# A change to a kernel

A Trainium2 kernel in raw Bass. Each change is traced through the code before it is run; then its result is given, and at the end why.

## The inputs

From the reference program:

~~~python
D_MODEL = 1024
BATCH = 1
SEQ = 256
DEPTH = 1
HEAD_DIM = 64
A_HEADS = 4
B_HEADS = 4
C_HEADS = 8
C_KV_HEADS = 2
A_W = A_HEADS * HEAD_DIM
B_W = B_HEADS * HEAD_DIM
C_QW = C_HEADS * HEAD_DIM
C_KVW = C_KV_HEADS * HEAD_DIM
N_BRANCH = 3
IN_SIZES = (A_W, A_W, A_W, B_W, B_W, B_W, B_HEADS, C_QW, C_KVW, C_KVW, D_MODEL, D_MODEL, D_MODEL)
IN_COLS = sum(IN_SIZES)
MOBA_BLOCK = 256
MOBA_TOPK = 3
Q_BLOCK = 128
WINDOW = 128
NUM_BUCKETS = 32
MAX_DISTANCE = 4096
D_FF = 2816
CONV_WIDTH = 3
EPS = 1e-6
NEG = -1e30
SCALE = HEAD_DIM ** -0.5
MEM_LEN = 256
D_MIX = D_MODEL
D_RWKV = D_MIX // 2
D_CONV = D_MIX - D_RWKV
RWKV_HEAD = 64
RWKV_HEADS = D_RWKV // RWKV_HEAD
CONV_WIDTH_2 = 31
DECAY_LORA = 64
AAA_LORA = 64
MV_LORA = 32
GATE_LORA = 128
XA_HEADS = 4
XA_HEAD_DIM = D_MODEL // XA_HEADS
D_FF_2 = -(-8 * D_MODEL // (3 * 256)) * 256
RMS_EPS = 1e-6
LN_EPS = 1e-5
GN_EPS = 64e-5
DECAY_SCALE = math.exp(-0.5)
N_RWKV_COLS = 3 * D_RWKV + DECAY_LORA + AAA_LORA + GATE_LORA
def setup_inputs(seed=0):
    out = dict(first_inputs(seed))
    for name, value in second_inputs(seed + 1).items():
        if name != "x":
            out[name + "_2"] = value
    return out
def setup_inputs(seed=0):
    import zlib
    import numpy as np
    out = dict(_drawn_inputs(seed))
    spreads = {}
    factors = {'sinks': 3.041, 'conv_b': 2.691, 'conv_ln_b_2': 4.463, 'k_k_2': 7.708, 'lnx_b_2': 5.841}
    for name, (base, spread) in spreads.items():
        noise = np.random.default_rng([zlib.crc32(name.encode()), seed]).standard_normal(out[name].shape)
        drawn = base * np.exp(spread * noise) if base else spread * noise
        out[name] = __import__('jax').numpy.asarray(drawn.astype(out[name].dtype))
    for name, factor in factors.items():
        out[name] = (out[name] * factor).astype(out[name].dtype)
    return out
~~~

## The kernel

This version passes the check below. Parts that the changes do not touch are left out, as marked.

~~~python
import itertools
import math
from contextlib import ExitStack
import numpy as np
import concourse.bass as bass
from concourse import mybir
F32 = mybir.dt.float32
F32R = mybir.dt.float32r
ALU = mybir.AluOpType
ACT = mybir.ActivationFunctionType
AX = mybir.AxisListType
P = 128
T = 256
TT = T // P
D = 1024
KD = D // P
HD = 64
D_FF = 2816
FT = D_FF // P
PAIRS = FT // 2
# ... lines 21 to 30 left out
RAW = 4
# ... lines 32 to 47 left out
FIRST_UNIT, _n = {}, 0
for _name, _count in STAGE_UNITS:
    FIRST_UNIT[_name] = _n
    _n += _count
UNIT_SIGNAL, _others = {}, 0
for _name, _count in STAGE_UNITS:
    for _i in range(_count):
# ... lines 55 to 60 left out
        if _slab is None:
            _others += 1
            UNIT_SIGNAL[FIRST_UNIT[_name] + _i] = ("out_ready", _others)
        else:
            UNIT_SIGNAL[FIRST_UNIT[_name] + _i] = ("slab_used", FIRST_SLAB[_name] + _slab + 1)
# ... lines 66 to 73 left out
FILL = {"ln1": 0, "merged": 1, "ln2": 2, "mem": 3, "g0": 4, "mixed": 5, "g2": 6, "xa": 7, "g4": 8}
# ... lines 75 to 81 left out
ACCS = {"w_o": 0, "down": 1, "out2": 2, "wo2": 3, "down2": 4}
X_READY = {"w_o": 0, "down": 2, "ln_f": 4, "y1": 6, "y3": 8, "y5": 10}
X_AT = {"w_o": (1, 2), "down": (3, 5), "ln_f": (4, 6), "y1": (7, 8), "y3": (9, 10)}
# ... lines 85 to 104 left out
IN2 = {"lora": 2, "gate": (5, 0), "value": (6, 1), "k": (3, 4), "r": (7, 8), "v": (9, 10)}
# ... lines 106 to 116 left out
def gate_place(i):
    stage = "gates_" + "abc"[i // 4]
    return FIRST_SLAB[stage] + i % 4, FIRST_UNIT[stage] + i % 4
def mem_place(i):
    stage, j = ("mem_a", i) if i < MEM_A else ("mem_b", i - MEM_A) if i < MEM_A + MEM_B else ("mem_c", i - MEM_A - MEM_B)
    return FIRST_SLAB[stage] + j, FIRST_UNIT[stage] + j + (stage == "mem_b" and j >= 2)
# ... lines 123 to 125 left out
SEMAPHORES = (
    "consts_in", "masks_ready", "x_in_0", "x_in_1", "small_in", "bias_rows_out", "bias_in", "row_gain_in", "norm_gain_in", "more_masks", "stat_set", "first_gain", "gain_spread", "first_hi", "first_lo", "mem_in", "y_out",
    "hi_ready", "lo_ready", "slab_used",
    "first_turned", "first_taps", "glu_out",
    "out_ready", "out_freed_0", "out_freed_1", "acc_ready", "acc_half", "half_sum", "half_bias",
    "sumsq_ready", "rms_ready", "xn_ready", "xt_ready", "hT_hi_ready", "hT_lo_ready", "x_ready",
    "dve_step",
    "fb_split", "bias_ps_ready", "bias_row_ready", "fb_ready", "z_ready", "e_ready",
# ... lines 134 to 140 stand in the diff
    "kksq_ready", "kksum_ready", "kkmax_ready", "kkrs_ready", "kkinv_ready", "kkb_ready", "rk_ready", "bonus_ready",
    "feat_ready", "r_scaled", "k_weighted", "tok_ready", "tok_evac", "prod1_ready", "prod1_evac", "pvec_in", "fb_hi", "bonus_evac", "vb_ready",
    "turned_ready", "z_mm", "l_mm", "z_st_ready", "tz_mm", "t_mm", "t_ready", "tt_ready",
    "mv_ready", "mv_evac", "r_mm", "r_evac", "u_mm", "u_evac", "s_mm", "s_ready", "y_mm", "y2_mm", "y2_evac", "ysum_ready",
    "gc_ready", "gsq_ready", "gvar_ready", "grs_ready", "ginv_ready", "gb_ready", "gain_ready", "y_final",
    "xs_ready", "xnegmax", "xprobs", "xnorm", "xpT_ready",
# ... lines 147 to 152 left out
        self.engine, self.semaphore, self.count, self.turn, self.per_turn = engine, semaphore, 0, None, 0
# ... lines 154 to 161 left out
def build(nc, x_in, mem_in, weights, fb_w, pairs_vec, vec_in, rows_in, masks_in, late_in, onehot_in, table_in,
          row_small, lora_in, bias_scratch, out):
    with ExitStack() as ctx:
        def sb(name, shape, dt=F32, where=ctx):
            return where.enter_context(nc.sbuf_tensor(name, shape, dt))
        sems = {name: ctx.enter_context(nc.semaphore(name)) for name in SEMAPHORES}
        raw_in = [ctx.enter_context(nc.semaphore(f"raw_in_{s}")) for s in range(RAW)]
        out_freed = [sems["out_freed_0"], sems["out_freed_1"]]
        ps = ctx.enter_context(nc.psum_tensor("ps", [P, 8, 512], F32))
        whole = ExitStack()
        raw = sb("raw", [P, RAW, SLAB], F32, whole)
        whole.close()
        w_lo = sb("w_lo", [P, RAW, SLAB], F32R)
        w_hi = sb("w_hi", [P, RAW, SLAB], F32R)
# ... lines 176 to 183 stand in the diff
        spare = sb("spare", [P, 512])
        row_gain = sb("row_gain", [P, D])
        pvec = sb("pvec", [P, PAIRS, 16])
        masks = sb("masks", [P, MASK_WIDTH])
        vec = sb("vec", [P, VECS])
        omu = sb("omu", [P, 14])
# ... lines 190 to 220 left out
        ub = sb("ub", [P, 2, 2, 2, T], F32, feed)
# ... lines 222 to 271 left out
        def bank(b):
            return ps[:, b, :]
# ... lines 274 to 278 left out
        def _(sp):
# ... lines 280 to 284 left out
            with sp.Fori(0, turns) as turn:
                for s in range(RAW):
                    sp.wait_ge(sems["slab_used"], turn * RAW + (s + 1))
                    src = weights[bass.ds(turn * RAW + (RAW + s), 1)].rearrange("a p n -> (a p) n")
                    sp.dma_start(raw[:, s, :], src).then_inc(raw_in[s], 16)
            for n in range((turns + 1) * RAW, SLABS):
                sp.wait_ge(sems["slab_used"], n - RAW + 1)
# ... lines 292 to 299 left out
        def _(pool):
# ... lines 301 to 329 left out
            pool.wait_ge(sems["slab_used"], FIRST_SLAB["w_o"])
# ... lines 331 to 337 left out
            pool.wait_ge(sems["g_lo_ready"], PAIRS)
# ... lines 339 to 347 left out
            pool.wait_ge(sems["hT_lo_ready"], KD * FILL["mixed"] + 4)
# ... lines 349 to 354 left out
        def _(act):
# ... lines 356 to 367 left out
            def sumsq(name, src, waits=None, between=None, tiles=range(TT)):
# ... lines 369 to 399 left out
            def unit(u, turn=0):
                signal, count = UNIT_SIGNAL[u]
                act.wait_ge(sems[signal], count + 4 * turn)
                return bank(u % 2)
            def evacuated(u, instruction):
                instruction.then_inc(out_freed[u % 2], 1)
            def wait_unit(u):
                act.wait_ge(out_freed[u % 2], u // 2 + 1)
# ... lines 408 to 492 left out
            for k in range(KD):
                act.wait_ge(sems["merged_ready"], k // 2 + 1)
                A(hT_hi[:, k, :], mg[:, k, :], ACT.Copy).then_inc(sems["hT_hi_ready"], 1)
# ... lines 496 to 503 left out
            def g_high(f, p, turn=0):
                act.wait_ge(sems["prod_ready"], PAIRS * f + p + 1 + 2 * turn)
                A(gT_hi[:, bass.ds(2 * p + 4 * turn, 2), :], ub[:, p % 2, 1, :, :],
                  ACT.Copy).then_inc(sems["g_hi_ready"], 1)
            def up_pair(p, turn=0):
                n, u = FIRST_SLAB["up"] + 2 * p, FIRST_UNIT["up"] + 2 * p
                for s in range(2):
# ... lines 511 to 515 left out
                    if s == 0 and p >= 2:
                        act.wait_ge(sems["g_lo_ready"], p - 1 + 2 * turn)
                    for c in range(2):
                        col = 4 * (2 * s + c)
                        A(ub[:, p % 2, s, c, :], src[:, c * T:(c + 1) * T], ACT.Identity,
                          bias=pvec[:, bass.ds(p + 2 * turn, 1), col + 3], scale=pvec[:, bass.ds(p + 2 * turn, 1), col + 2])\
                            .then_inc(sems["base_ready"], 1)
# ... lines 523 to 527 left out
                else:
                    act.wait_ge(out_freed[u % 2], u // 2 + 1 + 2 * turn)
                A(ub[:, p % 2, 0, :, :], ub[:, p % 2, 0, :, :], ACT.Silu).then_inc(sems["silu_ready"], 1)
# ... lines 531 to 575 left out
            def conv_out():
                act.wait_ge(sems["conv_mm"], 1)
                for i in range(4):
                    A(partial[:, i, :], bank(4 + i), ACT.Copy).then_inc(sems["conv_evac"], 1)
# ... lines 580 to 625 left out
                    A(rwide("P"), rwide("P"), ACT.Exp, scale=-DECAY_SCALE).then_inc(sems["decay_ready"], 1)
# ... lines 627 to 682 left out
            for t in range(4):
                A(hT_hi[:, t, :], cacc[:, t, :], ACT.Copy).then_inc(sems["hT_hi_ready"], 1)
            act.wait_ge(sems["gc_ready"], 1)
            for half in range(2):
                A(rwide("tmp")[:, half * 512:half * 512 + 512], bank(2 + half), ACT.Square).then_inc(sems["gsq_ready"], 1)
            act.wait_ge(sems["gvar_ready"], 1)
            A(rs[:, :], bank(FIRST_UNIT["mem_c"] % 2)[:, 0:T], ACT.Sqrt, scale=1.0 / HD, bias=m("gn_eps"))\
                .then_inc(sems["grs_ready"], 1)
            def acc_tile(name):
                return lambda t: (act.wait_ge(sems["acc_ready"], ACCS[name] + 1) if t == 0 else
                                  act.wait_ge(sems["slab_used"], ACC_END[name]))
            memory_until("gc")
            for t in range(4):
                act.wait_ge(sems["y_final"], t // 2 + 1)
                A(hT_hi[:, 4 + t, :], rt("kk", t), ACT.Copy).then_inc(sems["hT_hi_ready"], 1)
            splits(FIRST_SLAB["out2"] + 3)
            splits(FIRST_SLAB["mem_c"])
            root_table(1)
            sumsq("y1", lambda t: banks(4 + 2 * t, 2), acc_tile("out2"))
# ... lines 702 to 705 left out
            n0, u0, n_w = FIRST_SLAB["wq"], FIRST_UNIT["wq"], FIRST_SLAB["wo2"]
            def sumsq_acc(name, stage, t):
                sumsq(name, lambda t: banks(4 + 2 * t, 2), acc_tile(stage), tiles=(t,))
            def queries(h):
                evacuated(u0 + h, A(q2T[:, 2 * h:2 * h + 2, :].rearrange("p a n -> p (a n)"), unit(u0 + h), ACT.Copy,
# ... lines 711 to 717 left out
            def cross_transposed(h):
# ... lines 719 to 721 left out
                A(xpT[:, h % 2, :, :].rearrange("p a n -> p (a n)"), bank(CROSS_TURNED[h]), ACT.Copy)\
                    .then_inc(sems["xpT_evac"], 1)
            def cross_high(h):
                act.wait_ge(sems["xpv_ready"], h + 1)
                for j in range(2):
                    A(hT_hi[:, 2 * h + j, :], ps[:, CROSS_OUT[h], j * T:(j + 1) * T], ACT.Copy)\
# ... lines 728 to 733 left out
            for h in range(2):
# ... lines 735 to 738 left out
                if h == 0:
                    act.wait_ge(sems["slab_used"], n0 + 4)
# ... lines 741 to 748 left out
            splits(FIRST_SLAB["gu2"] - 1)
            root_table(0)
            sumsq_acc("y3", "wo2", 0)
            splits(FIRST_SLAB["gu2"])
            sumsq_tile("g4", "y3", 0)
            sumsq_acc("y3", "wo2", 1)
            fill_tile("g4", 0)
            sumsq_tile("g4", "y3", 1)
            fill_tile("g4", 1)
# ... lines 758 to 777 stand in the diff
                gu_pair(p)
            with act.Fori(0, (PAIRS - 3) // 2) as turn:
                gu_pair(3, turn)
                gu_pair(4, turn)
            next_slab[0] = FIRST_SLAB["down2"] + 1 + AHEAD
            gu_high(PAIRS - 1)
# ... lines 784 to 787 left out
            A(tok[:, 1, 0, :], bank(6), ACT.Square, accum_out=stat[:, 40:41]).then_inc(sems["half_sum"], 1)
            act.wait_ge(sems["slab_used"], ACC_END["down2"])
            col = 4 * STATS["y5"] + 1
            A(tok[:, 1, 1, :], bank(7), ACT.Square, accum_out=stat[:, col:col + 1]).then_inc(sems["sumsq_ready"], 1)
# ... lines 792 to 796 left out
        def _(dve):
# ... lines 798 to 812 left out
            def unit(u, turn=0):
                signal, count = UNIT_SIGNAL[u]
                dve.wait_ge(sems[signal], count + 4 * turn)
                return bank(u % 2)
            def evacuated(u, instruction):
                instruction.then_inc(out_freed[u % 2], 1)
            def wait_unit(u, turn=0):
                dve.wait_ge(out_freed[u % 2], u // 2 + 1 + 2 * turn)
# ... lines 821 to 840 left out
            def fill_part(name, t, half, place):
                dve.wait_ge(sems["hT_hi_ready"], KD * FILL[name] + 2 * place + 2)
                ks, cols = slice(4 * half, 4 * half + 4), slice(t * P, (t + 1) * P)
                V.tensor_tensor(hT_lo[:, ks, cols], bank(transposed_half(t, half)).rearrange("p (k n) -> p k n", k=4),
                                hT_hi[:, ks, cols].bitcast(F32), ALU.subtract).then_inc(sems["hT_lo_ready"], 2)
# ... lines 846 to 902 left out
            def maxima(g):
                kind, _ = HEAD_GROUPS[g]
                dve.wait_ge(sems["scores_freed"], 2 * g + 2)
                both = ast[:, 56:88].rearrange("p (q h) -> p q h", q=TT)[:, :, 4 * g:4 * g + 4]
# ... lines 907 to 918 left out
                V.tensor_scalar(neg, both, -1.0, None, ALU.mult).then_inc(sems["negmax_ready"], 1)
# ... lines 920 to 945 left out
            V.tensor_tensor_scan(out=forget[:, 3, :], data0=m("ones_all")[0:4, 0:1].broadcast_to([4, T]), data1=forget[:, 2, :],
                                 initial=0.0, op0=ALU.mult, op1=ALU.add).then_inc(sems["cum_row_ready"], 1)
# ... lines 948 to 972 left out
            def gated(branch, q):
                u = FIRST_UNIT["proj_" + "abc"[branch]] + q
                gate = sig[:, 8 * branch + 2 * q:8 * branch + 2 * q + 2, :].rearrange("p a n -> p (a n)")
# ... lines 976 to 979 left out
            def merged(branch, q):
                part = mg[:, 2 * q:2 * q + 2, :].rearrange("p a n -> p (a n)")
                wait_unit(FIRST_UNIT["proj_" + "abc"[branch]] + q)
# ... lines 983 to 1019 left out
            def add_acc(name, tiles=range(TT)):
                for t in tiles:
                    if t == 0:
                        dve.wait_ge(sems["acc_ready"], ACCS[name] + 1)
                    else:
                        dve.wait_ge(sems["slab_used"], ACC_END[name])
                    V.tensor_tensor(x[:, t, :], x[:, t, :], banks(4 + 2 * t, 2), ALU.add).then_inc(sems["x_ready"], 1)
# ... lines 1027 to 1036 left out
            def g_low(f, p, turn=0):
                dve.wait_ge(sems["g_hi_ready"], PAIRS * f + p + 1 + 2 * turn)
                src = bank(6).rearrange("p (a n) -> p a n", a=2) if f and p == 0 else ub[:, p % 2, 1, :, :]
                V.tensor_tensor(gT_lo[:, bass.ds(2 * p + 4 * turn, 2), :], src,
                                gT_hi[:, bass.ds(2 * p + 4 * turn, 2), :].bitcast(F32), ALU.subtract)\
                    .then_inc(sems["g_lo_ready"], 1)
            def up_pair(p, turn=0):
                n, u = FIRST_SLAB["up"] + 2 * p, FIRST_UNIT["up"] + 2 * p
                for s in range(2):
# ... lines 1046 to 1050 left out
                    dve.wait_ge(sems["base_ready"], 4 * p + 2 * s + 2 + 8 * turn)
# ... lines 1052 to 1074 left out
                dve.wait_ge(sems["silu_ready"], p + 1 + 2 * turn)
                V.tensor_tensor(ub[:, p % 2, 1, :, :], ub[:, p % 2, 0, :, :], ub[:, p % 2, 1, :, :], ALU.mult)\
                    .then_inc(sems["prod_ready"], 1)
# ... lines 1078 to 1142 left out
            for i in range(11):
# ... lines 1144 to 1149 left out
                if i in IN2["value"]:
# ... lines 1151 to 1153 left out
                    gate = rwide("tmp")[:, half * 512:half * 512 + 512]
                    dst = gate if i == 1 else glu[:, 2 * half:2 * half + 2, TAPS - 1:]
                    if i != 1:
                        gate, src = (a.rearrange("p (a n) -> p a n", a=2) for a in (gate, src))
# ... lines 1158 to 1169 left out
                        do(V.tensor_tensor_scan(out=rt("P", t), data0=m("scan"), data1=rt("w", t), initial=0.0,
                                                op0=ALU.mult, op1=ALU.add))
# ... lines 1172 to 1189 left out
                    do(V.tensor_copy(pc[:, :, :], r4("P")[:, :, CHUNK - 1:T:CHUNK]))
# ... lines 1191 to 1267 left out
            for c in range(CHUNKS):
# ... lines 1269 to 1272 left out
                for e in range(2):
                    turned = turned_rows(c, e)
# ... lines 1275 to 1317 left out
            V.tensor_tensor(rwide("w"), rwide("w"), banks(6, 2), ALU.add).then_inc(sems["ysum_ready"], 1)
# ... lines 1319 to 1330 left out
            for half in range(2):
# ... lines 1332 to 1334 left out
                do(V.tensor_tensor(rwide("kk")[:, span], rwide("kk")[:, span], bank(2 + half), ALU.mult))
                settle()
                dve.wait_ge(sems["vb_ready"], 1)
                V.tensor_tensor(rwide("kk")[:, span], rwide("kk")[:, span], rwide("v")[:, span], ALU.add)\
                    .then_inc(sems["y_final"], 1)
            for t in range(4):
                dve.wait_ge(sems["y_final"], t // 2 + 1)
                fill_low(FILL["mixed"], 4 + t, rt("kk", t))
            splits(n_o + 2)
            def add_normed(name, gain, between=None, parts=1, tiles=range(TT)):
                dve.wait_ge(sems["row_gain_in"], 16 * (gain + 1))
                for t in tiles:
                    dve.wait_ge(sems["sumsq_ready"], STAT_AT[name, t])
                    do(V.tensor_tensor(xn[:, t, :], banks(4 + 2 * t, 2), row_gain[:, :], ALU.mult))
                    if t and between:
                        between()
                    inverse = inverse_rms(name, t)
                    for part in range(parts):
                        cols = slice(part * D // parts, (part + 1) * D // parts)
                        V.scalar_tensor_tensor(out=x[:, t, cols], in0=xn[:, t, cols], scalar=inverse, in1=x[:, t, cols],
                                               op0=ALU.mult, op1=ALU.add).then_inc(sems["x_ready"], 1)
# ... lines 1356 to 1360 left out
            n0, n_w = FIRST_SLAB["wq"], FIRST_SLAB["wo2"]
            splits(n0 + 2)
            def cross_max(h):
                dve.wait_ge(sems["xs_ready"], h + 1)
                do(V.tensor_reduce(cst[:, 2 * h:2 * h + 2], bank(2 + h % 2).rearrange("p (q n) -> p q n", q=TT), AX.X,
# ... lines 1366 to 1369 left out
            def cross_low(h):
                dve.wait_ge(sems["hT_hi_ready"], KD * FILL["xa"] + 2 * h + 2)
                for j in range(2):
                    fill_low(FILL["xa"], 2 * h + j, ps[:, CROSS_OUT[h], j * T:(j + 1) * T])
# ... lines 1374 to 1395 left out
            splits(n_w + 3)
            cross_low(3)
            splits(FIRST_SLAB["gu2"] - 1)
            add_normed("y3", 2, tiles=(0,))
            splits(FIRST_SLAB["gu2"])
            normed("g4", (0,), 2)
# ... lines 1402 to 1417 stand in the diff
                gu_pair(3, turn)
                gu_pair(4, turn)
            next_slab[0] = FIRST_SLAB["down2"] + 1 + AHEAD
            g_low(1, PAIRS - 1)
            splits(SLABS - 1)
            add_normed("y5", 3, parts=2, tiles=(0,))
            dve.wait_ge(sems["half_sum"], 1)
            V.tensor_scalar(stat[:, 41:42], stat[:, 40:41], 1.0 / D, EPS, ALU.mult, ALU.add).then_inc(sems["half_bias"], 1)
            for half in range(2):
# ... lines 1427 to 1429 left out
                do(V.tensor_tensor(xn[:, 1, cols], bank(6 + half), row_gain[:, cols], ALU.mult))
            inverse = inverse_rms("y5", 1)
            for half in range(2):
                cols = slice(half * 512, half * 512 + 512)
                V.scalar_tensor_tensor(out=x[:, 1, cols], in0=xn[:, 1, cols], scalar=inverse, in1=x[:, 1, cols],
                                       op0=ALU.mult, op1=ALU.add).then_inc(sems["x_ready"], 1)
        @block.tensor
        def _(pe):
            mm = nc.tensor.matmul
            def slab(n, turn=0):
                pe.wait_ge(sems["lo_ready"], n + 1 + SLABS_PER_TURN * turn)
                return w_hi[:, n % RAW, :], w_lo[:, n % RAW, :]
            def used(instruction):
                instruction.then_inc(sems["slab_used"], 1)
            def bank_free(u, turn=0):
                if u >= 2:
                    pe.wait_ge(out_freed[u % 2], u // 2 + 2 * turn)
            def operand(fill, k):
                pe.wait_ge(sems["hT_lo_ready"], KD * fill + k + 1)
            def three(dst, left, right, first, last):
                mm(dst, left[0], right[0], start=first, stop=False)
                mm(dst, left[0], right[1], start=False, stop=False)
                return mm(dst, left[1], right[0], start=False, stop=last)
            def features(n, u, fill, turn=0, tiles=2, between=None):
                bank_free(u, turn)
                hi, lo = slab(n, turn)
                for c in range(tiles):
                    if c and between:
                        between()
                    for k in range(KD):
                        if fill is not None and c == 0:
                            operand(fill, k)
# ... lines 1462 to 1467 stand in the diff
                hi, lo = slab(n)
                for c in range(2):
                    for k in range(KD):
                        w = slice(k * T + c * P, k * T + (c + 1) * P)
                        last = three(ps[:, u % 2, c * T:(c + 1) * T], (hi[:, w], lo[:, w]),
                                     (hT_hi[:, k, :], hT_lo[:, k, :]), k == 0, k == KD - 1)
                        if c == 1 and k == KD - 1:
                            used(last)
                        yield
            def unit_done(instruction):
                instruction.then_inc(sems["out_ready"], 1)
# ... lines 1479 to 1494 left out
            def first_features(n, u, waits):
                bank_free(u)
                hi, lo = w_hi[:, n % RAW, :], w_lo[:, n % RAW, :]
                for c in range(2):
                    for half in range(2):
                        for left, right in ((hi, hT_hi), (hi, hT_lo), (lo, hT_hi)):
                            if c == 0:
                                waits(half, left is lo, right is hT_lo)
                            for k in range(4 * half, 4 * half + 4):
                                w = slice(k * T + c * P, k * T + (c + 1) * P)
                                last = mm(ps[:, u % 2, c * T:(c + 1) * T], left[:, w], right[:, k, :],
                                          start=(k == 0 and left is hi and right is hT_hi), stop=(k == KD - 1 and left is lo))
                used(last)
            def first_slab(stage, name):
# ... lines 1509 to 1511 left out
                def ready(half, low_weights, low_rows):
                    if not low_weights:
                        pe.wait_ge(sems["hT_lo_ready" if low_rows else "hT_hi_ready"], KD * FILL[name] + 6 + 2 * half)
                first_features(FIRST_SLAB[stage], FIRST_UNIT[stage], ready)
            def token_products(name, left, ready, then=None, together=1, halves=False):
                n0, count = FIRST_SLAB[name], dict(STAGE_SLABS)[name]
                def product(i, t):
                    hi, lo = slab(n0 + i)
                    by_half = halves and t == 1 and i == count - 1
                    for one, other in itertools.product(range(2), range(2)):
                        half, kk = (one, other) if by_half else (other, one)
                        k = 2 * i + kk
                        a = [part[:, k, t * P:(t + 1) * P] for part in left]
                        w = slice(kk * D + half * 512, kk * D + half * 512 + 512)
                        last = three(bank(4 + 2 * t + half), a, (hi[:, w], lo[:, w]), k == 0, k == 2 * count - 1)
                        if by_half and (half, kk) == (0, 1):
                            last.then_inc(sems["acc_half"], 1)
                    if t == 1:
                        used(last)
                    elif i == count - 1:
                        last.then_inc(sems["acc_ready"], 1)
                for i in range(count - together):
                    ready(i)
                    for t in range(TT):
                        product(i, t)
                    if then:
                        then(i)
                for t in range(TT):
                    for i in range(count - together, count):
                        if t == 0:
                            ready(i)
                        product(i, t)
            def token_half(stage, name, s, t, between=None):
                n, u, place = FIRST_SLAB[stage] + s, FIRST_UNIT[stage] + s, KD * FILL[name] + 4 * t
                hi, lo = slab(n)
                dst, cols = ps[:, u % 2, t * T:(t + 1) * T], slice(t * P, (t + 1) * P)
                for part, rights in ((hT_hi, (hi, lo)), (hT_lo, (hi,))):
                    for k in range(KD):
                        if s == 0 and k % 4 == 0:
                            pe.wait_ge(sems["hT_hi_ready" if part is hT_hi else "hT_lo_ready"], place + 2 * (k // 4) + 2)
# ... lines 1552 to 1570 left out
            def turn_up(s):
                u = FIRST_UNIT["up"] + s
                pe.wait_ge(out_freed[u % 2], u // 2 + 1)
                turn_first(ub[:, 1, s, :, :].rearrange("p a n -> p (a n)"), bank(6 + s))
            def turn_in2():
                u = FIRST_UNIT["in2"] + 1
                pe.wait_ge(out_freed[u % 2], u // 2 + 1)
                turn_first(rwide("tmp")[:, 512:1024], bank(7))
            def turn_gu2():
                u = FIRST_UNIT["gu2"] + 1
                pe.wait_ge(out_freed[u % 2], u // 2 + 1)
                turn_first(ub[:, 0, 1, :, :].rearrange("p a n -> p (a n)"), bank(6))
            def token_narrow(n, u, first, width, between=None):
                hi, lo = slab(n)
# ... lines 1585 to 1602 left out
            def first_ready(half, low_weights, low_rows):
# ... lines 1604 to 1607 left out
                else:
                    pe.wait_ge(sems["hT_hi_ready"], KD * FILL["ln1"] + 4 * half + 4)
# ... lines 1610 to 1641 left out
            def scores(g, after):
                kind, _ = HEAD_GROUPS[g]
                pe.wait_ge(out_freed[after % 2], after // 2 + 1)
                pe.wait_ge(sems["scores_freed"], 2 * g)
                for pair in range(2):
                    qtile, ktile = {"A": (pair, 2 + pair), "B": (4 + pair, 6 + pair), "C": (8 + 2 * (g - 2) + pair, 12)}[kind]
# ... lines 1648 to 1661 left out
            def weighted_values(o):
# ... lines 1663 to 1666 left out
                for t, cols in enumerate((slice(0, T), slice(T, 384))):
                    for i in range(2):
                        col = {"A": 128 * pair + 64 * i, "B": 256 + 128 * pair + 64 * i, "C": 512 + 64 * i}[HEAD_GROUPS[g][0]]
                        last = mm(ps[64 * i:64 * i + 64, 6 + o % 2, t * P:T], v_tok[:, t, col:col + 64],
# ... lines 1671 to 1697 left out
            def gate_slab(i, between=None):
                n, u = gate_place(i)
                used(features(n, u, None, between=between))
            def project(branch):
                stage, depth = "proj_" + "abc"[branch], (2, 2, 4)[branch]
                n, u, width = FIRST_SLAB[stage], FIRST_UNIT[stage], (D, D, 512)[branch]
                for q in range(4):
                    if q == 0 or branch == 2 and q == 2:
                        hi, lo = slab(n + q // 2)
                    bank_free(u + q)
                    at = q % 2 if branch == 2 else q
                    for c in range(2):
                        for k in range(depth):
                            w = slice(k * width + (2 * at + c) * P, k * width + (2 * at + c + 1) * P)
                            last = three(ps[:, (u + q) % 2, c * T:(c + 1) * T], (hi[:, w], lo[:, w]),
                                         (oT_hi[:, 2 * branch + k, :], oT_lo[:, 2 * branch + k, :]), k == 0, k == depth - 1)
                    used(last) if UNIT_SIGNAL[u + q][0] == "slab_used" else unit_done(last)
# ... lines 1715 to 1722 left out
                gate_slab(i)
            gate_slab(7, transposed(3))
            values(3)
            pe.wait_ge(sems["oT_lo_ready"], 4)
            project(1)
            for i in range(8, 12):
# ... lines 1729 to 1746 stand in the diff
                if i == 5:
                    for u in (FIRST_UNIT["mem_a"] - 2, FIRST_UNIT["mem_a"] - 1):
                        pe.wait_ge(out_freed[u % 2], u // 2 + 1)
                    transpose_memory()
                pe.wait_ge(sems["g_lo_ready"], i + 1)
            def memory_slab(i):
                n, u = mem_place(i)
                bank_free(u)
                hi, lo = slab(n)
                for c in range(2):
                    for k in range(KD):
                        part = slice(c * P, (c + 1) * P)
                        if i < 4:
                            w = slice(k * T + c * P, k * T + (c + 1) * P)
                            left, right = (hi[:, w], lo[:, w]), (hTm_hi[:, k, :], hTm_lo[:, k, :])
                        else:
                            w = slice(k * T, (k + 1) * T)
                            left, right = (hTm_hi[:, k, part], hTm_lo[:, k, part]), (hi[:, w], lo[:, w])
                        last = three(ps[:, u % 2, c * T:(c + 1) * T], left, right, k == 0, k == KD - 1)
                        if c == 1 and k == KD - 1:
                            used(last)
                        yield
            token_products("down", gT, down_ready, together=2)
            operand(FILL["mem"], KD - 1)
# ... lines 1771 to 1776 left out
            def loras():
# ... lines 1778 to 1780 left out
                def product(i, rows, j, t):
                    return mm(banks(2 + 2 * i, 2)[:, t * T:(t + 1) * T], lora_w[rows, j, t * P:(t + 1) * P],
# ... lines 1783 to 1790 left out
            def head_rows(b, name, signal):
                for t in range(4):
                    last = mm(ps[32 * t:32 * t + 32, b, 0:T], m("heads"), rt(name, t), start=True, stop=True)
                last.then_inc(sems[signal], 1)
            def spread(b, signal):
                for t in (0, 2, 1, 3):
                    rows = slice(64 * (t // 2), 64 * (t // 2) + 64)
                    last = mm(banks(b, 2)[:, t * T:(t + 1) * T], m("spread")[rows, t * P:(t + 1) * P], rs[rows, :],
# ... lines 1799 to 1807 left out
            def convolution():
                pe.wait_ge(sems["taps_ready"], PE_TILES)
                u = FIRST_UNIT["in2"] + IN2["value"][0]
                pe.wait_ge(out_freed[u % 2], u // 2 + 1)
# ... lines 1812 to 1919 left out
            for level in range(1, LEVELS):
                pe.wait_ge(sems["t_ready"], 2 * level)
                blockwise(2, LT, stacked(T_st), 1, 0, "z_mm")
                if level == 1:
                    for u in (u0 + 9, u0 + 10):
                        pe.wait_ge(out_freed[u % 2], u // 2 + 1)
# ... lines 1926 to 1932 left out
                else:
                    pe.wait_ge(sems["rk_ready"], 1)
                    for t in range(4):
                        last = mm(banks(4, 2)[:, t * T:(t + 1) * T], ones_head, rt("Pprev", t), start=True, stop=True)
# ... lines 1937 to 1948 left out
            for c in range(CHUNKS):
                mt, rows = c // 2, chunk_rows(c)
                for t, e in heads:
                    at = (2 * t + e) * 64
                    last = mm(ps[turned_rows(c, e), 6 + e, (4 * mt + t) * 64:(4 * mt + t + 1) * 64],
# ... lines 1954 to 1957 left out
            for c in range(CHUNKS):
                mt, rows = c // 2, chunk_rows(c)
                chunk = slice(c * CHUNK, (c + 1) * CHUNK)
                if c > 0:
# ... lines 1962 to 1964 left out
                    for t, e in heads:
                        last = mm(ps[turned_rows(c, e), 2 + e, t * 64:(t + 1) * 64], rt("kk", t)[64 * e:64 * e + 64, chunk],
# ... lines 1967 to 1970 left out
                for t, e in heads:
                    turned = turned_rows(c, e)
                    last = mm(ps[rows, 4 + e, T + t * 64:T + (t + 1) * 64], tt_st[turned, 8 * e + 2 * t + mt, :],
                              r_side[turned, e, t, :], start=True, stop=True)
                last.then_inc(sems["u_mm"], 1)
                if c > 0:
                    for t, e in heads:
                        er = slice(64 * e, 64 * e + 64)
                        last = mm(ps[er, 2 + e, T + t * CHUNK:T + (t + 1) * CHUNK], state[er, c % 2, t, :],
# ... lines 1980 to 1983 left out
                if c < CHUNKS - 1:
                    for t, e in heads:
                        at, er = (2 * t + e) * 64, slice(64 * e, 64 * e + 64)
                        mm(ps[er, 5, t * HD:(t + 1) * HD], tok[rows, 1, mt, at:at + 64], tok[rows, 0, mt, at:at + 64],
                           start=True, stop=False)
                        last = mm(ps[er, 5, t * HD:(t + 1) * HD], tok[rows, 2, mt, at:at + 64], u_side[rows, e, t, :],
                                  start=False, stop=True)
                    last.then_inc(sems["s_mm"], 1)
                for t, e in heads:
                    at, er, u = (2 * t + e) * 64, slice(64 * e, 64 * e + 64), 8 * e + 2 * t + mt
                    dst = banks(6, 2)[er, t * T + c * CHUNK:t * T + (c + 1) * CHUNK]
                    mm(dst, tok[rows, 0, mt, at:at + 64], by_kr[rows, u, :], start=True, stop=False)
                    last = mm(dst, u_side[rows, e, t, :], by_br[rows, u, :], start=False, stop=True)
# ... lines 1997 to 2000 left out
            for t in range(4):
                last = mm(banks(2, 2)[:, t * T:(t + 1) * T], m("center"), rt("w", t), start=True, stop=True)
            last.then_inc(sems["gc_ready"], 1)
            fill("gc")
            bank_free(FIRST_UNIT["mem_c"])
            pe.wait_ge(sems["gsq_ready"], 2)
            head_rows(FIRST_UNIT["mem_c"] % 2, "tmp", "gvar_ready")
            def out_ready(i):
                if i == 1:
# ... lines 2010 to 2016 stand in the diff
            def query_slab(i):
                used(features(n0 + i, u0 + i, None))
            def cross_scores(h):
                pe.wait_ge(out_freed[(u0 + h) % 2], (u0 + h) // 2 + 1)
                if h >= 2:
                    pe.wait_ge(sems["xprobs"], 2 * (h - 1))
                for qt in range(TT):
                    for j in range(2):
                        last = mm(ps[:, 2 + h % 2, qt * T:(qt + 1) * T], q2T[:, 2 * h + j, qt * P:(qt + 1) * P],
# ... lines 2026 to 2034 left out
            def cross_values(h):
                pe.wait_ge(sems["xpT_evac"], h + 1)
                for j in range(2):
                    for mt in range(TT):
                        last = mm(ps[:, CROSS_OUT[h], j * T:(j + 1) * T], vm[:, mt, (2 * h + j) * P:(2 * h + j + 1) * P],
# ... lines 2040 to 2051 left out
            cross_scores(3)
            cross_transposes(2)
            def cross_ready(i):
                operand(FILL["xa"], 3 if i == 0 else 2 * i + 1)
            def cross_next(i):
                if i < 2:
# ... lines 2058 to 2064 stand in the diff
    j, i = np.arange(P)[:, None], np.arange(P)[None, :]
    same = j // CHUNK == i // CHUNK
    parts = {"ident": j == i, "ones_head": same, "ones_all": np.ones((P, P))}
    c = np.arange(CHUNK)[None, :]
    parts["strict_st"], parts["incl_st"], parts["ident_st"] = j % CHUNK < c, j % CHUNK <= c, j % CHUNK == c
    blocked = np.where(i <= j, 0.0, NEG)
# ... lines 2071 to 2093 left out
def kernel(**inputs):
# ... lines 2095 to 2105 left out
    up, gu = columns(v["w_up"][0]), columns(v["w_gu_2"][0])
    in2 = columns(v["w_in_first_2"])
    kv, gates = columns(v["wkv_2"][0]), columns(w_in[:, 2308:])
    def interleaved(slabs):
        return slabs.reshape(2, PAIRS, P, SLAB).transpose(1, 0, 2, 3).reshape(2 * PAIRS, P, SLAB)
    weights = np.concatenate([
        columns(w_in[:, 0:1536]), columns(w_in[:, 2052:2308]), columns(qc), gates[0:4],
        rows(v["w_pa"][0]), gates[4:8], rows(v["w_pb"][0]), gates[8:12], w_pc.transpose(2, 1, 0, 3).reshape(2, P, SLAB), rows(v["w_o"][0]),
        interleaved(up), rows(v["w_down"][0]),
# ... lines 2115 to 2118 left out
    pairs_vec = taps.reshape(4, 2, PAIRS, 2, P).transpose(4, 2, 1, 3, 0).reshape(P, PAIRS, 16)
# ... lines 2120 to 2144 left out
~~~

## The check

Each version is built for the chip and then run in the instruction-level simulator with its race detector on. The run must end, and the outputs must be finite and agree with the reference within bounds. A version can fail by a data race, a semaphore race, a deadlock, NaN or inf, wrong values, a read of memory that it has not written, or a refusal by the build. The simulator fills memory that was never written with NaN and refuses most reads of bytes that still belong to an earlier tile.

## Change 1, to the kernel above

~~~diff
--- before.py
+++ after.py
@@ -134,7 +134,7 @@
     "log1p_ready", "cum_row_ready", "cum_row_out", "cum_in", "cum_ready", "cum_tok_ready", "forget_ready", "scores_ready", "scores_freed",
     "negmax_ready", "probs_ready", "sink_ready", "norm_ready", "pT_ready", "pT_evac", "pv_ready",
     "oT_hi_ready", "oT_lo_ready", "merged_ready",
-    "base_ready", "silu_ready", "prod_ready", "g_hi_ready", "g_lo_ready",
+    "base_ready", "gate_silu", "gated_value", "silu_ready", "prod_ready", "g_hi_ready", "g_lo_ready",
     "late_in", "taps_ready", "shift_base", "conv_mm", "conv_evac", "conv_sum", "conv_dve", "cacc_ready", "cmean_ready",
     "csq_ready", "cn_ready", "csilu_ready",
     "lora_in", "lora_ready", "lora_out", "logw_ready", "cum2_ready", "decay_ready", "kk_ready",
@@ -176,8 +176,8 @@
         x = sb("x", [P, TT, D])
         xn = sb("xn", [P, TT, D])
         shared = ExitStack()
-        hT_hi = sb("hT_hi", [P, KD, T], F32R, shared)
-        hT_lo = sb("hT_lo", [P, KD, T], F32R, shared)
+        hT = sb("hT", [P, 2, KD, T], F32R, shared)
+        hT_hi, hT_lo = hT[:, 0, :, :], hT[:, 1, :, :]
         shared.close()
         tok = sb("tok", [P, 3, TT, 512])
         state = sb("state", [P, 2, 4, HD])
@@ -758,20 +758,22 @@
             def gu_pair(p, turn=0):
                 n, u = FIRST_SLAB["gu2"] + 2 * p, FIRST_UNIT["gu2"] + 2 * p
                 split(n + 1 + AHEAD, turn)
-                src = unit(u, turn)
-                if p >= 2:
-                    act.wait_ge(sems["g_lo_ready"], PAIRS + p - 1 + 2 * turn)
-                A(ub[:, p % 2, 0, :, :].rearrange("p a n -> p (a n)"), src, ACT.Silu).then_inc(out_freed[u % 2], 1)
-                if p > 0:
+                gate = ub[:, p % 2, 0, :, :].rearrange("p a n -> p (a n)")
+                if p == 0:
+                    A(gate, unit(u, turn), ACT.Silu).then_inc(out_freed[u % 2], 1)
+                else:
                     gu_high(p - 1, turn)
+                    if p >= 2:
+                        act.wait_ge(sems["g_lo_ready"], PAIRS + p - 1 + 2 * turn)
+                    act.wait_ge(out_freed[u % 2], u // 2 + 1 + 2 * turn)
+                    A(gate, gate, ACT.Silu).then_inc(sems["gate_silu"], 1)
                 split(n + 2 + AHEAD, turn)
             def gu_high(p, turn=0):
                 if p == 0:
                     act.wait_ge(sems["first_turned"], 4)
                     src = bank(6).rearrange("p (a n) -> p a n", a=2)
                 else:
-                    u = FIRST_UNIT["gu2"] + 2 * p + 1
-                    act.wait_ge(out_freed[u % 2], u // 2 + 1 + 2 * turn)
+                    act.wait_ge(sems["gated_value"], p + 2 * turn)
                     src = ub[:, p % 2, 1, :, :]
                 A(gT_hi[:, bass.ds(2 * p + 4 * turn, 2), :], src, ACT.Copy).then_inc(sems["g_hi_ready"], 1)
             for p in range(3):
@@ -1402,16 +1404,27 @@
             add_normed("y3", 2, lambda: fill_tile("g4", 0), tiles=(1,))
             normed("g4", (1,), 2)
             fill_tile("g4", 1)
+            def gu_sum(p, s, u, turn):
+                dve.wait_ge(sems["slab_used"], UNIT_SIGNAL[u][1] + 4 * turn)
+                both = ps[:, 2 * (u % 2):2 * (u % 2) + 2, :]
+                evacuated(u, V.tensor_reduce(ub[:, p % 2, s, :, :], both.rearrange("p c (h n) -> p c n h", h=2), AX.X, ALU.add))
             def gu_pair(p, turn=0):
                 n, u = FIRST_SLAB["gu2"] + 2 * p, FIRST_UNIT["gu2"] + 2 * p
                 split(n + 1 + AHEAD, turn)
                 if p > 0:
                     g_low(1, p - 1, turn)
+                    gu_sum(p, 0, u, turn)
                 split(n + 2 + AHEAD, turn)
-                src = unit(u + 1, turn)
-                wait_unit(u, turn)
-                evacuated(u + 1, V.tensor_tensor(ub[:, p % 2, 1, :, :].rearrange("p a n -> p (a n)"),
-                                                 ub[:, p % 2, 0, :, :].rearrange("p a n -> p (a n)"), src, ALU.mult))
+                gate, value = (ub[:, p % 2, s, :, :].rearrange("p a n -> p (a n)") for s in range(2))
+                if p == 0:
+                    src = unit(u + 1, turn)
+                    wait_unit(u, turn)
+                    evacuated(u + 1, V.tensor_tensor(value, gate, src, ALU.mult))
+                else:
+                    dve.wait_ge(sems["gate_silu"], p + 2 * turn)
+                    gu_sum(p, 1, u + 1, turn)
+                    wait_unit(u + 1, turn)
+                    V.tensor_tensor(value, gate, value, ALU.mult).then_inc(sems["gated_value"], 1)
             for p in range(3):
                 gu_pair(p)
             with dve.Fori(0, (PAIRS - 3) // 2) as turn:
@@ -1462,6 +1475,20 @@
                         w = slice(k * T + c * P, k * T + (c + 1) * P)
                         last = three(ps[:, u % 2, c * T:(c + 1) * T], (hi[:, w], lo[:, w]),
                                      (hT_hi[:, k, :], hT_lo[:, k, :]), k == 0, k == KD - 1)
+                return last
+            def doubled(n, u, turn=0, between=None):
+                bank_free(u, turn)
+                hi, lo = slab(n, turn)
+                for c in range(2):
+                    if c and between:
+                        between()
+                    if c and u == FIRST_UNIT["gu2"] + 2:
+                        pe.wait_ge(out_freed[(u - 1) % 2], (u - 1) // 2 + 1)
+                    dst = bank(2 * (u % 2) + c)
+                    for k in range(KD):
+                        w = slice(k * T + c * P, k * T + (c + 1) * P)
+                        mm(dst, hi[:, w], hT[:, :, k, :], start=(k == 0), stop=False)
+                        last = mm(dst[:, T:2 * T], lo[:, w], hT_hi[:, k, :], start=False, stop=(k == KD - 1))
                 return last
             def features_in_steps(n, u):
                 bank_free(u)
@@ -1729,18 +1756,24 @@
                 gate_slab(i)
             pe.wait_ge(sems["oT_lo_ready"], 8)
             project(2)
-            hT = (hT_hi, hT_lo)
-            token_products("w_o", hT, lambda i: operand(FILL["merged"], 2 * i + 1), together=2)
+            hT_parts = (hT_hi, hT_lo)
+            token_products("w_o", hT_parts, lambda i: operand(FILL["merged"], 2 * i + 1), together=2)
             def feed_loop(name, norm):
                 n0, u0 = FIRST_SLAB[name], FIRST_UNIT[name]
                 transposes(norm, 0)
                 first_pair(name, norm, (lambda: turn_up(0)) if name == "up" else None)
                 for j in range(2, 6):
                     turned = {("up", 2): lambda: turn_up(1), ("gu2", 3): turn_gu2}.get((name, j))
-                    used(features(n0 + j, u0 + j, None, between=turned))
+                    if name == "up":
+                        used(features(n0 + j, u0 + j, None, between=turned))
+                    else:
+                        used(doubled(n0 + j, u0 + j, between=turned))
                 with pe.Fori(0, (PAIRS - 3) // 2) as turn:
                     for j in range(6, 10):
-                        used(features(n0 + j, u0 + j, None, turn))
+                        if name == "up":
+                            used(features(n0 + j, u0 + j, None, turn))
+                        else:
+                            used(doubled(n0 + j, u0 + j, turn))
             gT = (gT_hi, gT_lo)
             feed_loop("up", "ln2")
             def down_ready(i):
@@ -2010,7 +2043,7 @@
                     pe.wait_ge(sems["ginv_ready"], 1)
                     spread(2, "gb_ready")
                 operand(FILL["mixed"], 2 * i + 1)
-            token_products("out2", hT, out_ready)
+            token_products("out2", hT_parts, out_ready)
             memory_slabs(8 - MEM_C, 8, "g2", ())
             n0, u0 = FIRST_SLAB["wq"], FIRST_UNIT["wq"]
             first_slab("wq", "g2")
@@ -2058,7 +2091,7 @@
                     cross_values(2 + i)
                 if i == 0:
                     cross_transposes(3)
-            token_products("wo2", hT, cross_ready, cross_next, together=2)
+            token_products("wo2", hT_parts, cross_ready, cross_next, together=2)
             feed_loop("gu2", "g4")
             token_products("down2", gT, lambda i: pe.wait_ge(sems["g_lo_ready"], PAIRS + i + 1), together=2, halves=True)
 def shape_constants():
~~~

### Trace

1. Hunks in order.
- `SEMAPHORES`: adds `gate_silu` and `gated_value`.
- SBUF: `hT_hi` and `hT_lo` become views of one `hT` [P, 2, KD, T].
- ScalarE `gu_pair`/`gu_high`: for p >= 1 the Silu runs in place in `ub`; `gu_high` waits on `gated_value`.
- VectorE: `gu_sum` reduces two PSUM banks into `ub`; `gu_pair` uses it for p >= 1.
- TensorE `doubled`: 512-column products into banks `2 * (u % 2) + c`.
- `feed_loop`: gu2 slabs from j = 2 call `doubled`.
- Tuple `hT` becomes `hT_parts` at w_o, out2 and wo2.

2. Layout of `hT`. The two old tensors took 8 * 256 * 4 = 8192 bytes each; the new one takes 16384. After `shared.close()`, `tok` (12288), `state` (2048) and `spare` (2048) fill the same 16384 bytes. Addresses and aliases therefore do not move. Do tests such as `part is hT_hi` and `right is hT_lo` survive? Each name is bound once to one view object and passed around under that name, so identity holds. Slices such as `hT_hi[:, ks, cols].bitcast(F32)` are slices of a view. In the TensorE function the local tuple `hT` is gone, so `hT[:, :, k, :]` in `doubled` reaches the outer tensor, and the printed users of the tuple are all renamed. Closed.

3. Arithmetic of `doubled`. `mm(dst, hi[:, w], hT[:, :, k, :], start=(k == 0), stop=False)` streams 2 x 256 = 512 elements, the moving limit, into one 2 KiB bank. Columns 0:256 collect hi*h_hi and 256:512 collect hi*h_lo. The second call adds lo*h_hi to `dst[:, T:2 * T]`. The half sum equals the three products of `three`. Both operands are F32R and the output is F32.
The first matmul at k = 0 clears the bits of the bank and sets all 512 columns, so the narrower `start=False` accumulates (the Trainium skill, PSUM). Each c has its own bank, so no second start clears an open sum. Columns 0:256 never receive `stop=True`. The same page says that last_mm has no observable effect; the last write of the bank does carry the stop. What the builder makes of that flag is not printed.

4. `gu_sum` operand. `both` is [P, 2, 512], rearranged to [P, 2, 256, 2] with h innermost at step 256. Reduction over X gives [P, 2, 256], the shape of `ub[:, p % 2, s, :, :]`. There is one PSUM input, F32 to F32 in SBUF, and partitions come from dim 0. The argument order agrees with `cross_max`. Feature tile c lands at index a = c, as the old `src[:, c * T...]` did. Closed.

5. Banks on the first trips. Let u0 be `FIRST_UNIT["gu2"]`; its parity comes from omitted lines, so both cases are run.
Even u0: the first pair sits in banks 0 and 1. Unit u0+2 writes bank 0 after `bank_free` has seen u0 freed. Its c = 1 writes bank 1, which the p = 0 multiply on VectorE reads; the added `pe.wait_ge(out_freed[(u - 1) % 2], (u - 1) // 2 + 1)` waits for u0+1. Unit u0+3 writes banks 2 and 3.
Odd u0: u0+2 takes banks 2 and 3; u0+3 takes 0 and 1. `bank_free(u0+3)` waits for u0+1, whose VectorE multiply followed `wait_unit(u)`, so u0 is free too.
From then on unit u reuses the banks of u-2, freed by one `gu_sum` that reads both banks. Four units per turn keep the parity.

6. Who last used banks 2 and 3? Cross scores used `2 + h % 2`, and the transposes for g4 may use them through `transposed_half`, whose body is omitted. ScalarE and VectorE read the transposes to fill `hT_hi` and `hT_lo`. `token_half` at s = 0 waits on both ready semaphores up to `place + 4` for each t, reaching KD * FILL + 8 at t = 1. Those fills, and the softmax work before them that fed wo2, precede u0+2. Banks 4 to 7 are not touched by `doubled`; bank 6 keeps `turn_gu2`. Closed by the `token_half` waits.

7. Counts. `out_freed` still receives one increment per unit: ScalarE for u0, VectorE for u0+1, then VectorE for all. Can the ScalarE increment for u0 and the VectorE one for u0+2 be unordered? The latter follows `slab_used` of u0+2, which TensorE raises only after `bank_free(u0+2)` saw the former. Ordered.
`gate_silu`: p = 1 gives 1, p = 2 gives 2; turn 0 gives 3 and 4; turn 3 gives 9 and 10. VectorE waits for p + 2 * turn: 1, 2, 3, 4, ..., 9, 10.
`gated_value`: same values. ScalarE `gu_high(p-1)` in pair 2 waits for 1; in pair 3 at turn 0 for 2; in pair 4 at turn 3 for 9; the final `gu_high(10)` for 10. Matches. `gu_high(0)` still waits for `first_turned` and reads bank 6.

8. Deadlock, p = 1. VectorE `g_low(1, 0)` waits for ScalarE `gu_high(0)`, which waits for `first_turned` from `turn_gu2` inside j = 3, c = 1. TensorE gets there after u0+2, which needs u0 and u0+1 freed (both p = 0 work), and `bank_free(u0+3)`, which needs u0+1. Neither needs `gu_sum`. VectorE then sums u0+2, ScalarE runs Silu, VectorE sums u0+3 and multiplies.
Middle pair p: `gu_high(p-1)` needs the multiply of p-1, which is done; `g_low(p-1)` follows; `gu_sum(p, 0)` needs `doubled(u)`, whose banks were freed in pair p-1; Silu needs that sum. ScalarE's wait `PAIRS + p - 1 + 2 * turn` names g_low of p-2, already issued in VectorE's pair p-1. Splits stay at the same slab distances; with four slots, the furthest needs unit u-1 used, which no later sum gates. No cycle.

9. `ub` hazards. `gu_sum(p, 0)` overwrites the gate of p-2. Its last reader is the multiply of p-2, which signalled `gated_value` (or led to `first_turned` for p = 0), then `g_hi_ready`, which VectorE waited on in `g_low`. `gu_sum(p, 1)` overwrites the value of p-2, read by ScalarE (covered by `g_hi_ready`) and by `g_low(p-2)`, covered through ScalarE's `g_lo_ready` wait and then `gate_silu`. For p = 2, the TensorE transpose of `ub[:, 0, 1]` is covered by `first_turned`.
Same-engine reads: the skill warns that VectorE does not make read-after-write safe. The multiply reads the value just summed, but `wait_unit(u + 1, turn)` waits on that sum's own increment. The gate was summed by VectorE and rewritten by ScalarE; `gate_silu` covers it, and ScalarE itself waited on `out_freed[u % 2]`.

10. PSUM collisions: while VectorE sums one pair of banks, TensorE may write only the other pair. At the end down2 uses banks 4 to 7, and bank 6's readers finished before its `g_lo_ready` waits reach PAIRS + 1. Two new semaphores add little to the list.

11. Weighing. No fault is found. The riskiest new access is u0+2's write of bank 1 beside the p = 0 multiply, closed by the explicit `out_freed[(u - 1) % 2]` wait; next comes the in-place gate, closed by `gate_silu`. What remains is builder acceptance of the 3-D moving operand against a flat 512-column output, and the stop flag. The forecast is that it passes.

Verdict before the run: it passes the check (chance of passing: 85 in 100).

### Result

The version passed the check. It also gave the right result on a Trainium2 chip.

## Why change 1 passed

A near version deadlocked:

~~~text
DeadlockException: Deadlock detected!
simulate(): machine quiescent with 12 timeline(s) still parked — deadlock:
  Core 0: DVE waits for ACT, ACT waits for DVE.
  The program has branches, so an instruction said to be still to come may never run.
  Core 0: DVE is stuck at I-2268 (TensorTensor, kernel.py:1042): g_hi_ready (Sem168) is 11 and must be >= 12. ACT I-975 (Activation, kernel.py:778) would add 1, but comes 1 instruction after I-973, where ACT is stuck; 4 more instructions would add to it.
[cut]
~~~

From that version to this one:

~~~diff
--- before.py
+++ after.py
@@ -763,9 +763,9 @@
                     A(gate, unit(u, turn), ACT.Silu).then_inc(out_freed[u % 2], 1)
                 else:
+                    gu_high(p - 1, turn)
                     if p >= 2:
                         act.wait_ge(sems["g_lo_ready"], PAIRS + p - 1 + 2 * turn)
                     act.wait_ge(out_freed[u % 2], u // 2 + 1 + 2 * turn)
                     A(gate, gate, ACT.Silu).then_inc(sems["gate_silu"], 1)
-                    gu_high(p - 1, turn)
                 split(n + 2 + AHEAD, turn)
             def gu_high(p, turn=0):
@@ -1407,5 +1407,5 @@
             def gu_sum(p, s, u, turn):
                 dve.wait_ge(sems["slab_used"], UNIT_SIGNAL[u][1] + 4 * turn)
-                both = ps[:, u % 2:u % 2 + 3:2, :]
+                both = ps[:, 2 * (u % 2):2 * (u % 2) + 2, :]
                 evacuated(u, V.tensor_reduce(ub[:, p % 2, s, :, :], both.rearrange("p c (h n) -> p c n h", h=2), AX.X, ALU.add))
             def gu_pair(p, turn=0):
@@ -1483,5 +1483,7 @@
                     if c and between:
                         between()
-                    dst = ps[:, u % 2 + 2 * c, :]
+                    if c and u == FIRST_UNIT["gu2"] + 2:
+                        pe.wait_ge(out_freed[(u - 1) % 2], (u - 1) // 2 + 1)
+                    dst = bank(2 * (u % 2) + c)
                     for k in range(KD):
                         w = slice(k * T + c * P, k * T + (c + 1) * P)
~~~

The easiest break is the ring between ScalarE and VectorE in `gu_pair`. From p = 1 on, ScalarE's in-place Silu waits on `out_freed[u % 2]`, which VectorE raises in `gu_sum(p, 0, u, turn)`. VectorE issues that sum only after `g_low(1, p - 1, turn)`, which waits on `g_hi_ready`, raised by ScalarE's `gu_high(p - 1, turn)`. The passing kernel calls `gu_high(p - 1, turn)` before the Silu's waits, so each engine's wait is met by earlier work.

The near version called it after the Silu. At p = 1 `g_low(1, 0)` needs PAIRS * 1 + 0 + 1 = 12, with PAIRS = 11. The message says just that: VectorE is stuck at I-2268 with `g_hi_ready` at 11, needing 12, and the next increment, ScalarE I-975, comes 1 instruction after I-973, where ScalarE is stuck. The message does not name the semaphore that holds I-973, but it says that ScalarE waits for VectorE. In the near version's order the step just before `gu_high(0)` is the Silu of p = 1, whose only wait at p = 1 is on `out_freed[u % 2]`, raised by `gu_sum(1, 0, ...)`. The other differing lines change which PSUM banks a unit uses and add a TensorE wait; they leave this ring as it is. The cycle lies in the code's program order, so no timing avoids it.

The old body could put Silu first, because that Silu read the PSUM unit directly and needed nothing from VectorE's current pair. The deciding rule, that an engine's wait must not depend on its own later instruction, follows from the code and the message; the Trainium skill's page on hangs lists unsatisfiable waits as a cause.

The trace in hindsight. The forecast was right. Step 8 decided it: it runs p = 1 and a middle pair in the order `gu_high`, `g_low`, `gu_sum`, Silu and finds no cycle, though it never names the call order as the protection. The counts recompute: `gate_silu` and `gated_value` run 1 to 10, and `g_low` of p-2 gives PAIRS + p - 1. Several steps rested partly on left-out lines, among them step 6 on `transposed_half` and the body of `first_pair`, step 8 on `AHEAD` and `split`, step 5 on the parity of `FIRST_UNIT["gu2"]`, which it covered both ways. The result settles the doubts of steps 3 and 11: the build accepts the moving operand and the stop flags, and the chip gave the right result.

To carry over. When a change makes one engine's step wait for a sum that another engine issues after consuming the previous pair, check that the first engine produces that previous pair's data before it takes the new wait, starting with the first trip that uses the new path.
